# A change to a kernel

A Trainium2 kernel in Tile. Each change is traced through the code before it is run; then its result is given, and at the end why.

## The inputs

From the reference program:

~~~python
D_MODEL = 1024
BATCH = 1
SEQ = 2048
DEPTH = 1
HEAD_DIM = 64
SB_HEADS = 8
SB_WIDTH = SB_HEADS * HEAD_DIM
DIFF_HEADS = 4
DIFF_QK_WIDTH = DIFF_HEADS * 2 * HEAD_DIM
DIFF_V_DIM = 2 * HEAD_DIM
DIFF_WIDTH = DIFF_HEADS * DIFF_V_DIM
BLOCK_Q = 128
NORM_EPS = 1e-6
SPLIT_SIZES = (SB_WIDTH, SB_WIDTH, SB_WIDTH, SB_WIDTH,
               DIFF_QK_WIDTH, DIFF_QK_WIDTH, DIFF_WIDTH, DIFF_WIDTH,
               D_MODEL, D_MODEL)
IN_COLS = sum(SPLIT_SIZES)
kernel_name = "stickbreak_diffattn_gated_hybrid"
_drawn_inputs = setup_inputs
def setup_inputs(seed: int = 0) -> dict:
    key = jax.random.key(seed)
    ks = jax.random.split(key, 14)
    f32 = jnp.float32
    nrm = lambda k, shape, s: jax.random.normal(k, shape, f32) * s
    return {
        "x": nrm(ks[0], (BATCH, SEQ, D_MODEL), 1.0),
        "pre_norm_g": 1.0 + nrm(ks[1], (DEPTH, D_MODEL), 0.02),
        "w_in": nrm(ks[2], (DEPTH, D_MODEL, IN_COLS), D_MODEL ** -0.5),
        "b_gate": nrm(ks[3], (DEPTH, 2 * D_MODEL), 0.02),
        "lambda_q1": nrm(ks[4], (DEPTH, HEAD_DIM), 0.1),
        "lambda_k1": nrm(ks[5], (DEPTH, HEAD_DIM), 0.1),
        "lambda_q2": nrm(ks[6], (DEPTH, HEAD_DIM), 0.1),
        "lambda_k2": nrm(ks[7], (DEPTH, HEAD_DIM), 0.1),
        "subln_g": 1.0 + nrm(ks[8], (DEPTH, DIFF_V_DIM), 0.02),
        "w_o_sb": nrm(ks[9], (DEPTH, SB_WIDTH, D_MODEL), SB_WIDTH ** -0.5),
        "w_o_diff": nrm(ks[10], (DEPTH, DIFF_WIDTH, D_MODEL), DIFF_WIDTH ** -0.5),
        "w_out": nrm(ks[11], (DEPTH, D_MODEL, D_MODEL), D_MODEL ** -0.5),
        "post_norm_g": 1.0 + nrm(ks[12], (DEPTH, D_MODEL), 0.02),
    }
def setup_inputs(seed=0):
    import zlib
    import numpy as np
    out = dict(_drawn_inputs(seed))
    spreads = {}
    factors = {'b_gate': 8.0,
     'lambda_k1': 3.14,
     'lambda_q2': 3.304,
     'subln_g': 4.951,
     'post_norm_g': 4.086}
    for name, (base, spread) in spreads.items():
        noise = np.random.default_rng([zlib.crc32(name.encode()), seed]).standard_normal(out[name].shape)
        drawn = base * np.exp(spread * noise) if base else spread * noise
        out[name] = __import__('jax').numpy.asarray(drawn.astype(out[name].dtype))
    for name, factor in factors.items():
        out[name] = (out[name] * factor).astype(out[name].dtype)
    return out
~~~

## The kernel

This version passes the check below.

~~~python
from contextlib import ExitStack
import concourse.bass as bass
import concourse.tile as tile
from concourse import mybir
from concourse.masks import make_identity
from concourse._compat import with_exitstack
F32 = mybir.dt.float32
F32R = mybir.dt.float32r
BF16 = mybir.dt.bfloat16
F16 = mybir.dt.float16
I32 = mybir.dt.int32
AF = mybir.ActivationFunctionType
ALU = mybir.AluOpType
AX = mybir.AxisListType
PSUM = bass.MemoryType.PSUM
DRAM = bass.MemoryType.DRAM
P = 128
S = 2048
DM = 1024
NC = DM // P
HALF = 1024
CH = 512
CQ = 256
NPAIR = 4
NDIFF = 4
EPS = 1e-6
LATER = 150
LATER_AV = 50
LEAD = -1
AHEAD = 2
PACE = "S"
ORDER = ("Skkvvqq", "kkvvSqq", "kkvvSzzqq")
EACH = 4
HBANKS = (("S", "T"), ("S", "T"))
XTAGS = (("V",) * 4, ("row",) * 4)
SIDES = ((2, 2, 2, 2, 2, 2, 2, 6), (1, 1, 1, 2, 3, 3, 4, 5))
SCALE = 0.125
LAMBDA_INIT = 0.2
SLOPES = [2.0 ** (-8.0 * (h + 1) / NDIFF) for h in range(NDIFF)]
BIG = 1e30
OFF = dict(sb_q=0, sb_k=512, sb_v=1024, sb_z=1536, df_q=2048, df_k=2560, df_v=3072, df_z=3584, g=4096)
def key_chunks(L):
    out = []
    for c in range(0, L, HALF):
        end = min(L, c + HALF)
        while c < end:
            rest = end - c
            w = rest - 256 if CH < rest < CH + 256 else min(CH, rest)
            out.append((c, w))
            c += w
    return out
@with_exitstack
def hybrid_layer(ctx: ExitStack, tc: tile.TileContext, x, pre_g, w_in, b_gate, lq1, lk1, lq2, lk2, subln_g, w_o_sb, w_o_df, w_out, post_g, out):
    nc = tc.nc
    x2, out2, w2 = x[0], out[0], w_in[0]
    const = ctx.enter_context(tc.tile_pool(name="const", bufs=1))
    dram = ctx.enter_context(tc.tile_pool(name="dram", bufs=1, space=DRAM))
    hpool = ctx.enter_context(tc.tile_pool(name="hpool", bufs=2))
    small = ctx.enter_context(tc.tile_pool(name="small", bufs=2))
    psS = ctx.enter_context(tc.tile_pool(name="psS", bufs=3, space=PSUM))
    psT = ctx.enter_context(tc.tile_pool(name="psT", bufs=2, space=PSUM))
    psO = ctx.enter_context(tc.tile_pool(name="psO", bufs=1, space=PSUM))
    psP = ctx.enter_context(tc.tile_pool(name="psP", bufs=2, space=PSUM))
    ident = const.tile([P, P], F32, name="ident")
    make_identity(nc, ident)
    tc.cur_priority += 1000
    gpre = const.tile([P, NC], F32, name="gpre")
    bg = const.tile([P, 16], F32, name="bg")
    sg08 = const.tile([P, 1], F32, name="sg08")
    with nc.allow_non_contiguous_dma(reason="small vectors"):
        with tc.high_priority():
            nc.sync.dma_start(gpre, pre_g[0].rearrange("(c p) -> p c", p=P))
        nc.sync.dma_start(bg, b_gate[0].rearrange("(c p) -> p c", p=P))
        nc.sync.dma_start(sg08, subln_g[0].rearrange("(p o) -> p o", o=1))
    nc.vector.tensor_scalar_mul(sg08, sg08, 1.0 - LAMBDA_INIT)
    neglam = const.tile([P, 1], F32, name="neglam")
    tc.cur_priority -= 1000
    k_dram = [dram.tile([P, HALF], F32R, name=f"k_dram{i}") for i in range(16)]
    v_dram = [dram.tile([P, 8, P], F32R, name=f"v_dram{i}") for i in range(8)]
    vd_dram = [dram.tile([P, 8, P], F32R, name=f"vd_dram{i}") for i in range(2 * NDIFF)]
    zb_dram = [dram.tile([P, S], F32, name=f"zb_dram{i}") for i in range(NPAIR)]
    z_dram = [dram.tile([P, S], F32, name=f"z_dram{i}") for i in range(NDIFF)]
    g_dram = [dram.tile([P, S], F32, name=f"g_dram{i}") for i in range(16)]
    uh_dram = [dram.tile([P, S], F32R, name=f"uh_dram{i}") for i in range(8)]
    ul_dram = [dram.tile([P, S], F32R, name=f"ul_dram{i}") for i in range(8)]
    vcarry = const.tile([P, NPAIR], F32, name="vcarry")
    nc.vector.memset(vcarry, 0.0)
    def rsqrt(v, n, name):
        y = small.tile([P, 8], I32, name=f"{name}_y", tag="rs_y")[:, :n]
        t = small.tile([P, 8], F32, name=f"{name}_t", tag="rs_t")[:, :n]
        nc.vector.tensor_scalar(y, v.bitcast(I32), 1, None, ALU.logical_shift_right)
        nc.vector.tensor_scalar(y, y, -1.0, 1597463007.0, ALU.mult, ALU.add)
        yf = y.bitcast(F32)
        for _ in range(3):
            nc.vector.tensor_mul(t, yf, yf)
            nc.vector.scalar_tensor_tensor(t, t, -0.5, v, ALU.mult, ALU.mult)
            nc.vector.scalar_tensor_tensor(yf, t, 1.5, yf, ALU.add, ALU.mult)
        return yf
    class lane:
        def __init__(self, off):
            self.off = off
        def __enter__(self):
            tc.cur_priority = tc.cur_priority + self.off
        def __exit__(self, *e):
            tc.cur_priority = tc.cur_priority - self.off
    def copy(dst, src):
        nc.sync.dma_start(dst.bitcast(F32), src.bitcast(F32))
    def split_w(src, hi, lo, raw, engine):
        nc.sync.dma_start(raw, src)
        nc.gpsimd.tensor_scalar(hi, raw, 1.0, 0.0, ALU.mult, ALU.add)
        engine.tensor_sub(lo, raw, hi.bitcast(F32))
    ULO = nc.gpsimd
    WLO = nc.gpsimd
    early_w = {}
    pace = {"fill": [], "att": []}
    def mark(kind, ins):
        if kind in PACE:
            pace["att"].append(ins.ins)
    def pace_products():
        fill, att = pace["fill"], pace["att"]
        for f in range(0, len(fill), EACH):
            ins, seen = fill[f]
            at = min(len(att) * f // len(fill) - AHEAD, seen - 1)
            if at >= 0:
                tc.add_manual_dep(ins, att[at].name, mybir.DependencyInfo(mybir.DependencyClass.NoSync, mybir.DependencyReason.DATA), reason="pace")
        fill.clear()
        att.clear()
    def load_w(col, name):
        if col in early_w:
            return early_w.pop(col)
        hi = wpool.tile([P, 8, P], F32R, name=f"{name}_hi", tag="w_hi")
        lo = wpool.tile([P, 8, P], F32R, name=f"{name}_lo", tag="w_lo")
        src = w2[:, col:col + P].rearrange("(c p) n -> p c n", p=P)
        for k in range(2):
            cs = slice(4 * k, 4 * k + 4)
            split_w(src[:, cs, :], hi[:, cs, :], lo[:, cs, :], wpool.tile([P, 4, P], F32, name=f"{name}_raw{k}", tag="raw"), WLO)
        return hi, lo
    def mm3(ps, w, r, cs):
        n, last = 0, 3 * len(cs) - 1
        for c in cs:
            for a, b in ((w[0], r[0]), (w[0], r[1]), (w[1], r[0])):
                pace["fill"].append((nc.tensor.matmul(ps, a[:, c, :], b[c], start=n == 0, stop=n == last).ins, len(pace["att"])))
                n += 1
    BUFS = {"K": 6, "V": 6, "Q": 8, "row": 8, "Th": 2, "Tl": 3, "vt": 1, "dv": 1, "zs": 2, "u": 2, "bm": 1, "bd": 1}
    apool = None
    def T(shape, dt, name, tag):
        return apool.tile(shape, dt, name=name, tag=tag, bufs=BUFS[tag])
    def load_lambda():
        lv = T([P, 4, 64], F32, "lv", "vt")
        for i, a in enumerate((lq1, lk1, lq2, lk2)):
            nc.sync.dma_start(lv[:, i, :], a.to_broadcast((P, 64)))
        ls = small.tile([P, 8], F32, name="ls", tag="rs_t")
        lscr = T([P, 64], F32, "lscr", "dv")
        for i in range(2):
            nc.vector.tensor_tensor_reduce(lscr, lv[:, 2 * i, :], lv[:, 2 * i + 1, :], scale=1.0, scalar=0.0, op0=ALU.mult, op1=ALU.add, accum_out=ls[:, i:i + 1])
        nc.scalar.activation(ls[:, 2:4], ls[:, 0:2], AF.Sigmoid)
        nc.scalar.activation(ls[:, 4:6], ls[:, 0:2], AF.Sigmoid, scale=-1.0)
        nc.vector.reciprocal(ls[:, 4:6], ls[:, 4:6])
        nc.vector.tensor_mul(ls[:, 2:4], ls[:, 2:4], ls[:, 4:6])
        nc.vector.tensor_sub(neglam, ls[:, 3:4], ls[:, 2:3])
        nc.vector.tensor_scalar_add(neglam, neglam, -LAMBDA_INIT)
    hT = {}
    def load_x(hf, gl, tags):
        t0 = hf * HALF + gl * CH
        ss = small.tile([P, 8], F32, name=f"xss_{hf}_{gl}", tag="xss")
        xs = []
        sqs = [T([P, CH], F32, f"xsq_{hf}_{gl}_{m}", ("vt", "dv")[m]) for m in range(2)]
        for r in range(4):
            xt = T([P, DM], F32, f"x_{hf}_{gl}_{r}", tags[r])
            nc.sync.dma_start(xt, x2[t0 + r * P:t0 + (r + 1) * P, :])
            for m in range(2):
                nc.scalar.activation(sqs[m], xt[:, m * CH:(m + 1) * CH], AF.Square, accum_out=ss[:, 4 * m + r:4 * m + r + 1])
            xs.append(xt)
        for r2 in (slice(0, 2), slice(2, 4)):
            v = small.tile([P, 2], F32, name=f"xv_{hf}_{gl}_{r2.start}", tag="xv")
            nc.vector.tensor_add(v, ss[:, r2], ss[:, 4 + r2.start:4 + r2.stop])
            nc.vector.tensor_scalar(v, v, 1.0 / DM, EPS, ALU.mult, ALU.add)
            rstd = rsqrt(v, 2, f"xr_{hf}_{gl}_{r2.start}")
            for k, xt in enumerate(xs[r2]):
                nc.vector.tensor_scalar_mul(xt, xt, rstd[:, k:k + 1])
        return xs
    def build_h(hf, gl, xs):
        hh = hpool.tile([P, NC, CH], F32R, name=f"hh_{hf}_{gl}", tag="hh")
        hl = hpool.tile([P, NC, CH], F32R, name=f"hl_{hf}_{gl}", tag="hl")
        for c in range(NC):
            tag = HBANKS[hf][c % len(HBANKS[hf])]
            pool = {"pj": psP, "S": psS, "T": psT}[tag]
            ps = pool.tile([P, CH], F32, name=f"hps_{hf}_{gl}_{c}", tag=tag)
            with lane(LATER):
                for r in range(4):
                    nc.tensor.transpose(ps[:, r * P:(r + 1) * P], xs[r][:, c * P:(c + 1) * P], ident)
            nc.scalar.activation(hh[:, c, :], ps, AF.Copy, scale=gpre[:, c:c + 1])
            nc.vector.scalar_tensor_tensor(hl[:, c, :], ps, gpre[:, c:c + 1], hh[:, c, :].bitcast(F32), ALU.mult, ALU.subtract)
        hT[hf, gl] = [[t[:, c, :] for c in range(NC)] for t in (hh, hl)]
    def proj_ps(w, hf, gl, name):
        ps = psP.tile([P, CH], F32, name=name, tag="pj")
        with lane(LATER):
            mm3(ps, w, hT[hf, gl], range(NC))
        return ps
    def with_first(hf, tiles, store, tag, name):
        out_ = []
        for i, (t, d) in enumerate(zip(tiles, store)):
            if hf:
                t0 = T(list(t.shape), F32R, f"{name}{i}", tag)
                copy(t0, d)
                out_.append((t0, t))
            else:
                copy(d, t)
                out_.append((t,))
        return out_
    def proj_k(st, col, hf, idx, name):
        w = load_w(col, f"{name}_w")
        ka = T([P, HALF], F32R, f"{name}_a", "K")
        kb = T([P, HALF], F32R, f"{name}_b", "K")
        for gl in range(2):
            ps = proj_ps(w, hf, gl, f"{name}_ps{gl}")
            cs = slice(gl * CH, (gl + 1) * CH)
            nc.scalar.activation(ka[0:64, cs], ps[0:64], AF.Copy)
            nc.vector.tensor_sub(ka[64:128, cs], ps[0:64], ka[0:64, cs].bitcast(F32))
            nc.scalar.activation(kb[64:128, cs], ps[64:128], AF.Copy)
            nc.vector.tensor_sub(kb[0:64, cs], ps[64:128], kb[64:128, cs].bitcast(F32))
            if gl:
                st["K"] = with_first(hf, (ka, kb), k_dram[idx:idx + 2], "K", f"{name}_0")
            yield
    def proj_q(st, col, hf, scale, name):
        w = load_w(col, f"{name}_w")
        q = st["Q"] = [[None, None], [None, None]]
        for gl in range(2):
            ps = proj_ps(w, hf, gl, f"{name}_ps{gl}")
            q1s = [T([P, CH], F32R, f"{name}_1_{gl}_{hd}", "Q") for hd in range(2)]
            q2 = T([P, CH], F32R, f"{name}_2_{gl}", "Q")
            for hd in range(2):
                own, other = (slice(0, 64), slice(64, 128)) if hd == 0 else (slice(64, 128), slice(0, 64))
                q1 = q1s[hd]
                nc.scalar.activation(q1[own], ps[own], AF.Copy, scale=scale)
                if scale == 1.0:
                    nc.vector.tensor_sub(q2[own], ps[own], q1[own].bitcast(F32))
                else:
                    nc.vector.scalar_tensor_tensor(q2[own], ps[own], scale, q1[own].bitcast(F32), ALU.mult, ALU.subtract)
                copy(q1[other], q1[own])
                q[hd][gl] = (q1, q2[own])
            yield
    def proj_z(hf, gl, w, name):
        ps = proj_ps(w, hf, gl, name)
        sg = T([P, CH], F32, f"{name}_sg", "dv")
        nc.scalar.activation(sg, ps, AF.Sigmoid)
        zs = T([P, CH], F32, f"{name}_zs", "zs")
        nc.vector.tensor_mul(zs, ps, sg)
        return zs
    def side(hf):
        def z(d):
            w = load_w(OFF["df_z"] + d * P, f"zd{hf}{d}_w")
            for gl in range(2):
                t0 = hf * HALF + gl * CH
                zs = proj_z(hf, gl, w, f"zd{hf}{d}{gl}")
                nc.sync.dma_start(z_dram[d][:, t0:t0 + CH], zs)
                yield
        def g(k):
            w = load_w(OFF["g"] + k * P, f"g{hf}{k}_w")
            for gl in range(2):
                t0 = hf * HALF + gl * CH
                ps = proj_ps(w, hf, gl, f"g{hf}{k}{gl}")
                zs = T([P, CH], F32, f"g{hf}{k}{gl}_s", "zs")
                nc.scalar.activation(zs, ps, AF.Identity, bias=bg[:, k:k + 1])
                nc.sync.dma_start(g_dram[k][:, t0:t0 + CH], zs)
                yield
        return [z(d) for d in range(NDIFF)] + [g(k) for k in range(16)]
    def sb_project(p, hf):
        n = f"s{hf}{p}"
        st = {}
        def v():
            w = load_w(OFF["sb_v"] + p * P, f"{n}v_w")
            V = [T([P, 8, P], F32R, f"{n}v_{hd}", "V") for hd in range(2)]
            for gl in range(2):
                ps = proj_ps(w, hf, gl, f"{n}v_ps{gl}")
                vt = T([P, CH], F32, f"{n}vt{gl}", "vt")
                nc.scalar.activation(vt, ps, AF.Copy)
                dv = T([P, CH], F32, f"{n}dv{gl}", "dv")
                nc.vector.tensor_sub(dv[:, 0:1], vcarry[:, p:p + 1], vt[:, 0:1])
                nc.vector.tensor_sub(dv[:, 1:], vt[:, 0:CH - 1], vt[:, 1:])
                nc.vector.tensor_copy(vcarry[:, p:p + 1], vt[:, CH - 1:])
                pt = psP.tile([P, 4, P], F32, name=f"{n}vps{gl}", tag="pj")
                with lane(LATER):
                    for b in range(4):
                        nc.tensor.transpose(pt[:, b, :], dv[:, b * P:(b + 1) * P], ident)
                b0 = gl * 4
                for hd in range(2):
                    hi, lo = (slice(0, 64), slice(64, 128)) if hd == 0 else (slice(64, 128), slice(0, 64))
                    src = pt[:, :, hd * 64:(hd + 1) * 64]
                    nc.scalar.activation(V[hd][:, b0:b0 + 4, hi], src, AF.Copy)
                    nc.vector.tensor_sub(V[hd][:, b0:b0 + 4, lo], src, V[hd][:, b0:b0 + 4, hi].bitcast(F32))
                if gl:
                    st["V"] = with_first(hf, V, v_dram[2 * p:2 * p + 2], "V", f"{n}v0_")
                yield
        def z():
            w = load_w(OFF["sb_z"] + p * P, f"{n}z_w")
            for gl in range(2):
                t0 = hf * HALF + gl * CH
                zs = proj_z(hf, gl, w, f"{n}z{gl}")
                nc.sync.dma_start(zb_dram[p][:, t0:t0 + CH], zs)
                yield
        return [proj_q(st, OFF["sb_q"] + p * P, hf, 1.0, f"{n}q"), proj_k(st, OFF["sb_k"] + p * P, hf, 2 * p, f"{n}k"), v(), z()], st
    def store_u(u, idx, t0, name):
        uh = T([P, CH], F32R, f"{name}_uh", "Th")
        ul = T([P, CH], F32R, f"{name}_ul", "Tl")
        nc.scalar.activation(uh, u, AF.Copy)
        ULO.tensor_sub(ul, u, uh.bitcast(F32))
        copy(uh_dram[idx][:, t0:t0 + CH], uh)
        copy(ul_dram[idx][:, t0:t0 + CH], ul)
    def qk(ps, K, q, qs, c0, ww, hd):
        own = slice(64 * hd, 64 * hd + 64)
        nc.tensor.matmul(ps[:, :ww], q[0][:, qs], K[c0 // HALF][:, c0 % HALF:c0 % HALF + ww], start=True, stop=False)
        mark("S", nc.tensor.matmul(ps[:, :ww], q[1][:, qs], K[c0 // HALF][own, c0 % HALF:c0 % HALF + ww], start=False, stop=True))
    def qk_part(part, ps, K, q, qs, c0, ww, hd, last):
        own = slice(64 * hd, 64 * hd + 64) if part else slice(0, P)
        mark("S", nc.tensor.matmul(ps[:, :ww], q[part][:, qs], K[c0 // HALF][own, c0 % HALF:c0 % HALF + ww], start=part == 0, stop=last))
    def sb_group(p, hf, hd, gl, K, V, q, u):
        n = f"a{hf}{p}{hd}{gl}"
        G = 2 * hf + gl
        O = psO.tile([P, CH], F32, name=f"{n}_O", tag="O")
        prev = None
        for kc in range(G, -1, -1):
            R = [T([P, 2, CH], F32, f"{n}_R{kc}{k}", "row") for k in range(2)]
            for r in range(4):
                w = P * (r + 1) if kc == G else CH
                ww = max(w, 256)
                qs = slice(r * P, (r + 1) * P)
                ps = psS.tile([P, CH], F32, name=f"{n}_S{kc}{r}", tag="S")
                qk(ps, K, q, qs, kc * CH, ww, hd)
                bg_ = T([P, 2, CH], F32, f"{n}_b{kc}{r}", "row")
                b, g = bg_[:, 0, :w], bg_[:, 1, :w]
                nc.scalar.activation(b, ps[:, :w], AF.Sigmoid, scale=SCALE)
                if kc == G:
                    nc.gpsimd.affine_select(b[:, qs], b[:, qs], pattern=[[-1, P]], compare_op=ALU.is_gt, fill=0.0, base=0, channel_multiplier=1)
                nc.gpsimd.tensor_scalar(g, b, -1.0, 1.0, ALU.mult, ALU.add)
                init = 0.0 if kc == G else prev[r // 2][:, r % 2, 0:1]
                nc.vector.tensor_tensor_scan(R[r // 2][:, r % 2, :w][:, ::-1], g[:, ::-1], b[:, ::-1], init, ALU.mult, ALU.subtract)
            prev = R
            for j in range(4):
                r0 = j if kc == G else 0
                pt = psT.tile([P, CH], F32, name=f"{n}_T{kc}{j}", tag="T")
                for r in range(r0, 4):
                    mark("T", nc.tensor.transpose(pt[:, r * P:(r + 1) * P], R[r // 2][:, r % 2, j * P:(j + 1) * P], ident))
                hi = T([P, CH], F32R, f"{n}_h{kc}{j}", "Th")
                lo = T([P, CH], F32R, f"{n}_l{kc}{j}", "Tl")
                c0, m0 = r0 * P, min(r0 * P, 256)
                if m0 < c0:
                    nc.gpsimd.memset(hi[:, m0:c0].bitcast(F32), 0.0)
                    nc.gpsimd.memset(lo[:, m0:c0].bitcast(F32), 0.0)
                nc.scalar.activation(hi[:, c0:], pt[:, c0:], AF.Copy)
                nc.vector.tensor_sub(lo[:, c0:], pt[:, c0:], hi[:, c0:].bitcast(F32))
                lhs = V[kc // 2][:, (kc % 2) * 4 + j, :]
                with lane(LATER_AV):
                    nc.tensor.matmul(O[:, m0:], lhs, hi[:, m0:], start=kc == G and j == 0, stop=False)
                    mark("O", nc.tensor.matmul(O[:, m0:], lhs, lo[:, m0:], start=False, stop=kc == 0 and j == 3))
            yield 0.7 if kc == G else 1
        own, other = (slice(0, 64), slice(64, 128)) if hd == 0 else (slice(64, 128), slice(0, 64))
        nc.scalar.activation(u[own], O[other], AF.Copy)
        nc.vector.tensor_add(u[own], O[own], u[own])
    def sb_attend(p, hf, st):
        us = [T([P, CH], F32, f"u{hf}{p}{gl}", "u") for gl in range(2)]
        zs = zb_dram[p][:, hf * HALF:(hf + 1) * HALF]
        early = p + 1 < NPAIR
        if early:
            zt = T([P, 2, CH], F32, f"uz{hf}{p}", "bm")
            nc.sync.dma_start(zt, zs)
        for hd in range(2):
            for gl in range(2):
                yield from sb_group(p, hf, hd, gl, st["K"][hd], st["V"][hd], st["Q"][hd][gl], us[gl])
        for gl in range(2):
            t0 = hf * HALF + gl * CH
            if early:
                z = zt[:, gl, :]
            else:
                z = T([P, CH], F32, f"uz{hf}{p}{gl}", "Tl")
                nc.sync.dma_start(z, zs[:, gl * CH:(gl + 1) * CH])
            nc.vector.tensor_mul(us[gl], us[gl], z)
            store_u(us[gl], p, t0, f"us{hf}{p}{gl}")
    def df_project(d, hf):
        n = f"d{hf}{d}"
        st = {}
        def v():
            w = load_w(OFF["df_v"] + d * P, f"{n}v_w")
            V = [T([P, 8, P], F32R, f"{n}v_{e}", "V") for e in range(2)]
            for gl in range(2):
                ps = proj_ps(w, hf, gl, f"{n}v_ps{gl}")
                vt = T([P, CH], F32, f"{n}vt{gl}", "vt")
                nc.scalar.activation(vt, ps, AF.Copy)
                pt = psP.tile([P, 4, P], F32, name=f"{n}vps{gl}", tag="pj")
                with lane(LATER):
                    for b in range(4):
                        nc.tensor.transpose(pt[:, b, :], vt[:, b * P:(b + 1) * P], ident)
                bs = slice(gl * 4, gl * 4 + 4)
                nc.scalar.activation(V[0][:, bs, :], pt, AF.Copy)
                nc.vector.tensor_sub(V[1][:, bs, :], pt, V[0][:, bs, :].bitcast(F32))
                if gl:
                    st["V"] = with_first(hf, V, vd_dram[2 * d:2 * d + 2], "V", f"{n}v0_")
                yield
        return [proj_q(st, OFF["df_q"] + d * P, hf, SCALE, f"{n}q"), proj_k(st, OFF["df_k"] + d * P, hf, 8 + 2 * d, f"{n}k"), v()], st
    def df_row(d, hf, ii, st, bias, l1):
        n = f"f{hf}{d}"
        K, Q = st["K"], st["Q"]
        bm, bd = bias
        i = 8 * hf + ii
        L = P * (i + 1)
        gl, qs = ii // 4, slice((ii % 4) * P, (ii % 4 + 1) * P)
        units = [(c, min(HALF, L - c)) for c in range(0, L, HALF)]
        l2 = small.tile([P, 4], F32, name=f"{n}_l2_{ii}", tag="dl2")
        rows = [[T([P, HALF], F32, f"{n}_row{m}{k}_{ii}", "row") for k in range(len(units))] for m in range(2)]
        mxs = [small.tile([P, 8], F32, name=f"{n}_mx{m}_{ii}", tag="mx") for m in range(2)]
        ck = key_chunks(L)
        for ci, (c0, w) in enumerate(ck):
            pss = [psS.tile([P, CH], F32, name=f"{n}_S{ii}{m}{ci}", tag="S") for m in range(2)]
            for part in range(2):
                for m in range(2):
                    qk_part(part, pss[m], K[m], Q[m][gl], qs, c0, max(w, 256), m, part == 1)
            for m in range(2):
                b0 = S - P - P * i + c0
                own = P if ci == len(ck) - 1 else 0
                pieces = [(0, w - own, bm[:, b0:b0 + w - own], ci)] if w > own else []
                if own:
                    pieces.append((w - P, P, bd, 6))
                for p0, pw, bias_, col in pieces:
                    nc.vector.tensor_tensor_reduce(rows[m][(c0 + p0) // HALF][:, (c0 + p0) % HALF:(c0 + p0) % HALF + pw], pss[m][:, p0:p0 + pw], bias_, scale=1.0, scalar=-3e38, op0=ALU.add, op1=ALU.max, accum_out=mxs[m][:, col:col + 1])
        n_mx = len(ck) - (ck[-1][1] == P)
        for m in range(2):
            mx = mxs[m]
            if n_mx:
                nc.vector.tensor_reduce(mx[:, 5:6], mx[:, :n_mx], axis=AX.X, op=ALU.max)
                nc.vector.tensor_scalar(mx[:, 7:8], mx[:, 5:6], mx[:, 6:7], -1.0, ALU.max, ALU.mult)
            else:
                nc.vector.tensor_scalar(mx[:, 7:8], mx[:, 6:7], -1.0, None, ALU.mult)
        one = l1[:, ii:ii + 1]
        sums = [[one, l2[:, 0:1]]] if len(units) == 1 else [[l2[:, 2:3], l2[:, 0:1]], [l2[:, 3:4], l2[:, 1:2]]]
        for k, (c, w) in enumerate(units):
            for m in range(2):
                nc.scalar.activation(rows[m][k][:, :w], rows[m][k][:, :w], AF.Exp, bias=mxs[m][:, 7:8], accum_out=sums[k][m])
        if len(units) == 2:
            nc.vector.tensor_add(one, l2[:, 2:3], l2[:, 3:4])
            nc.vector.tensor_add(l2[:, 0:1], l2[:, 0:1], l2[:, 1:2])
        nc.vector.reciprocal(l2[:, 0:1], l2[:, 0:1])
        nc.vector.scalar_tensor_tensor(l2[:, 0:1], one, l2[:, 0:1], neglam, ALU.mult, ALU.mult)
        for k, (c, w) in enumerate(units):
            nc.vector.scalar_tensor_tensor(rows[0][k][:, :w], rows[1][k][:, :w], l2[:, 0:1], rows[0][k][:, :w], ALU.mult, ALU.add)
        return rows[0]
    def df_pair(d, hf, ii, st, rows, O):
        n = f"f{hf}{d}"
        V = st["V"]
        i = 8 * hf + ii
        for j0 in range(0, i, 2):
            pt = psT.tile([P, CH], F32, name=f"{n}_T{ii}{j0}", tag="T")
            edge = j0 + 1 == i
            for jj in range(2):
                for b in range(2):
                    if not (edge and jj == 1 and b == 0):
                        mark("T", nc.tensor.transpose(pt[:, (2 * jj + b) * P:(2 * jj + b + 1) * P], rows[b][(j0 + jj) // 8][:, (j0 + jj) % 8 * P:((j0 + jj) % 8 + 1) * P], ident))
            hi = T([P, CH], F32R, f"{n}_h{ii}{j0}", "Th")
            lo = T([P, CH], F32R, f"{n}_l{ii}{j0}", "Tl")
            if edge:
                nc.gpsimd.memset(hi[:, 2 * P:3 * P].bitcast(F32), 0.0)
                nc.gpsimd.memset(lo[:, 2 * P:3 * P].bitcast(F32), 0.0)
            for cs in (slice(0, 2 * P), slice(3 * P, 4 * P)) if edge else (slice(0, CH),):
                nc.scalar.activation(hi[:, cs], pt[:, cs], AF.Copy)
                nc.vector.tensor_sub(lo[:, cs], pt[:, cs], hi[:, cs].bitcast(F32))
            for jj in range(2):
                j = j0 + jj
                vh, vl = (V[e][j // 8][:, j % 8, :] for e in range(2))
                ms = slice(2 * jj * P, 2 * (jj + 1) * P)
                for e, (a, r) in enumerate(((vh, hi), (vh, lo), (vl, hi))):
                    mark("O", nc.tensor.matmul(O, a, r[:, ms], start=j == 0 and e == 0, stop=j == i and e == 2))
    def df_attend(d, hf, st):
        n = f"f{hf}{d}"
        bm = T([P, S - P], F16, f"{n}_bm", "bm")
        bd = T([P, P], BF16, f"{n}_bd", "bd")
        for k in range(2):
            bi = T([P, HALF], I32, f"{n}_bi{k}", "row")
            nc.gpsimd.iota(bi, pattern=[[1, HALF]], base=P - S + k * HALF, channel_multiplier=-1)
            w = HALF - k * P
            nc.gpsimd.tensor_scalar(bm[:, k * HALF:k * HALF + w], bi[:, :w], SLOPES[d], 0.0, ALU.mult, ALU.add)
        nc.gpsimd.tensor_scalar(bd, bi[:, HALF - P:], SLOPES[d], 0.0, ALU.mult, ALU.add)
        nc.gpsimd.affine_select(bd, bd, pattern=[[-1, P]], compare_op=ALU.is_ge, fill=-BIG, base=0, channel_multiplier=1)
        l1 = small.tile([P, 8], F32, name=f"{n}_l1", tag="dl1")
        for gl in range(2):
            t0 = hf * HALF + gl * CH
            u = T([P, CH], F32, f"{n}_u{gl}", "u")
            nc.sync.dma_start(u, z_dram[d][:, t0:t0 + CH])
            O = psO.tile([P, CH], F32, name=f"{n}_O{gl}", tag="O")
            rows = []
            for ii in range(4 * gl, 4 * gl + 4):
                rows.append(df_row(d, hf, ii, st, (bm, bd), l1))
                if ii % 2:
                    df_pair(d, hf, ii, st, rows, O[:, (ii % 4 - 1) * P:(ii % 4 + 1) * P])
                    rows = []
                yield 8 * hf + ii + 1
            ot = T([P, CH], F32, f"{n}_ot{gl}", "vt")
            nc.scalar.activation(ot, O, AF.Copy)
            po = psT.tile([P, CH], F32, name=f"{n}_UO{gl}", tag="T")
            ss = small.tile([P, 4], F32, name=f"{n}_ss{gl}", tag="dss")
            for b in range(4):
                nc.tensor.transpose(po[:, b * P:(b + 1) * P], ot[:, b * P:(b + 1) * P], ident)
            o = T([P, CH], F32, f"{n}_o{gl}", "dv")
            for b in range(4):
                nc.scalar.activation(o[:, b * P:(b + 1) * P], po[:, b * P:(b + 1) * P], AF.Square, accum_out=ss[:, b:b + 1])
            v = small.tile([P, 4], F32, name=f"{n}_v{gl}", tag="dv_")
            nc.vector.tensor_mul(v, l1[:, 4 * gl:4 * gl + 4], l1[:, 4 * gl:4 * gl + 4])
            nc.vector.tensor_scalar_mul(v, v, EPS)
            nc.vector.scalar_tensor_tensor(v, ss, 1.0 / P, v, ALU.mult, ALU.add)
            rstd = rsqrt(v, 4, f"{n}_r{gl}")
            for b in range(4):
                nc.vector.tensor_scalar_mul(o[:, b * P:(b + 1) * P], po[:, b * P:(b + 1) * P], rstd[:, b:b + 1])
            pt = psT.tile([P, CH], F32, name=f"{n}_UT{gl}", tag="T")
            for b in range(4):
                nc.tensor.transpose(pt[:, b * P:(b + 1) * P], o[:, b * P:(b + 1) * P], ident)
            nc.vector.scalar_tensor_tensor(u, pt, sg08, u, ALU.mult, ALU.mult)
            store_u(u, 4 + d, t0, f"{n}us{gl}")
    def load_wo():
        tiles = []
        for m in range(2):
            lo = hpool.tile([P, NC, CH], F32R, name=f"wol{m}", tag="hl")
            hi = hpool.tile([P, NC, CH], F32R, name=f"woh{m}", tag="hh")
            cs = slice(m * CH, (m + 1) * CH)
            for c in range(NC):
                src = (w_o_sb, w_o_df)[c // 4][0][(c % 4) * P:(c % 4 + 1) * P, cs]
                split_w(src, hi[:, c, :], lo[:, c, :], T([P, CH], F32, f"wo_raw{m}{c}", "Q"), nc.vector)
            tiles.append((hi, lo))
        return tiles
    def load_wout():
        out_ = []
        for m in range(2):
            parts = [[None] * NC, [None] * NC]
            for k in range(2):
                for e in (1, 0):
                    for h in range(2):
                        t = T([P, 2, CH], F32R, f"wt{m}{k}{e}{h}", ("KV"[k], "row")[m])
                        parts[e][4 * k + 2 * h:4 * k + 2 * h + 2] = [t[:, c, :] for c in range(2)]
            for c in range(NC):
                split_w(w_out[0][c * P:(c + 1) * P, m * CH:(m + 1) * CH], parts[0][c], parts[1][c], T([P, CH], F32, f"wt_raw{m}{c}", "Q"), nc.vector)
            out_.append(parts)
        return out_
    def load_u(q):
        t0 = q * CQ
        parts = []
        for e, store in enumerate((uh_dram, ul_dram)):
            ts_ = [T([P, 4, CQ], F32R, f"u{q}{e}{k}", "KV"[e]) for k in range(2)]
            parts.append([ts_[c // 4][:, c % 4, :] for c in range(8)])
            for c in range(8):
                copy(parts[e][c], store[c][:, t0:t0 + CQ])
        return parts
    def merge(q, wo):
        U = load_u(q)
        t0 = q * CQ
        if q % 2:
            mh, ml = ([T([P, 2, CQ], F32R, f"m{q}{part}{k}", "Q") for k in range(4)] for part in range(2))
        else:
            mh, ml = ([wpool.tile([P, 4, CQ], F32R, name=f"m{q}{part}{k}", tag=("w_hi", "w_lo")[part]) for k in range(2)] for part in range(2))
        mh, ml = ([t[:, c, :] for t in ts_ for c in range(t.shape[1])] for ts_ in (mh, ml))
        for db in range(8):
            n = f"y{q}{db}"
            w = [t[:, :, (db % 4) * P:(db % 4 + 1) * P] for t in wo[db // 4]]
            ps = psP.tile([P, 2, CQ], F32, name=n, tag="pj")
            gt = T([P, 2, CQ], F32, f"{n}g", "zs")
            for br in range(2):
                nc.sync.dma_start(gt[:, br, :], g_dram[8 * br + db][:, t0:t0 + CQ])
                with lane(LATER):
                    mm3(ps[:, br, :], w, U, range(4 * br, 4 * br + 4))
            nc.scalar.activation(gt, gt, AF.Sigmoid)
            nc.vector.tensor_mul(gt, ps, gt)
            nc.gpsimd.tensor_add(gt[:, 0, :], gt[:, 0, :], gt[:, 1, :])
            nc.scalar.activation(mh[db], gt[:, 0, :], AF.Copy)
            nc.vector.tensor_sub(ml[db], gt[:, 0, :], mh[db].bitcast(F32))
        return mh, ml
    def finish(q, M, wt, pgb):
        t0 = q * CQ
        for tb in range(CQ // P):
            rs = slice(t0 + tb * P, t0 + (tb + 1) * P)
            ss = small.tile([P, 2], F32, name=f"oss{q}{tb}", tag="oss")
            xrs, ors = [], []
            for m in range(2):
                cs = slice(m * CH, (m + 1) * CH)
                xr = T([P, CH], F32, f"xr{q}{tb}{m}", "Th")
                nc.sync.dma_start(xr, x2[rs, cs])
                ps = psS.tile([P, CH], F32, name=f"o{q}{tb}{m}", tag="S")
                i = 0
                for c in range(NC):
                    for a, b in ((0, 0), (0, 1), (1, 0)):
                        nc.tensor.matmul(ps, M[a][c][:, tb * P:(tb + 1) * P], wt[m][b][c], start=i == 0, stop=i == 3 * NC - 1)
                        i += 1
                sq = T([P, CH], F32, f"osq{q}{tb}{m}", "vt")
                orow = T([P, CH], F32, f"or{q}{tb}{m}", "Tl")
                nc.scalar.activation(sq, ps, AF.Square, accum_out=ss[:, m:m + 1])
                nc.vector.tensor_mul(orow, ps, pgb[m])
                xrs.append(xr)
                ors.append(orow)
            v = small.tile([P, 1], F32, name=f"ov{q}{tb}", tag="ov")
            nc.vector.tensor_add(v, ss[:, 0:1], ss[:, 1:2])
            nc.vector.tensor_scalar(v, v, 1.0 / DM, EPS, ALU.mult, ALU.add)
            rstd = rsqrt(v, 1, f"orr{q}{tb}")
            for m in range(2):
                nc.vector.scalar_tensor_tensor(xrs[m], ors[m], rstd, xrs[m], ALU.mult, ALU.add)
                nc.sync.dma_start(out2[rs, m * CH:(m + 1) * CH], xrs[m])
    with tc.tile_pool(name="wpool", bufs=2, reuse_waits="tile") as wpool, tc.tile_pool(name="att", bufs=1, reuse_waits="tile") as apool:
        xs = [load_x(0, gl, XTAGS[gl]) for gl in range(2)]
        for c in (OFF["sb_q"], OFF["sb_k"]):
            early_w[c] = load_w(c, f"first_w{c}")
        build_h(0, 0, xs[0])
        heads = [(hf, sb, i) for hf in range(2) for sb in (1, 0) for i in range(4)]
        project = lambda hf, sb, i: (sb_project if sb else df_project)(i, hf)
        def do(f):
            count[f] = count.get(f, 0) + 1
            next(f)
            if count[f] == 2:
                next(f, None)
        count = {}
        steps, st = project(*heads[0])
        for f in steps[:2]:
            do(f)
        build_h(0, 1, xs[1])
        for f in (*steps[:2], *(f for f in steps[2:] for _ in range(2))):
            do(f)
        sides = side(0)
        for k, (hf, sb, i) in enumerate(heads):
            nxt = heads[k + 1] if k + 1 < len(heads) else None
            turn = nxt and nxt[0] != hf
            if k == 2:
                load_lambda()
            mine = [f for f in sides[:SIDES[hf][k % 8]] for _ in range(2)]
            del sides[:SIDES[hf][k % 8]]
            fill, st2 = [], None
            if nxt and not turn:
                steps, st2 = project(*nxt)
                named = dict(zip("qkvz", steps))
                for c in ORDER[sb + nxt[1]]:
                    n = len(mine) if c == "S" else 1 if c == "s" else 0
                    fill += mine[:n]
                    del mine[:n]
                    if c in named:
                        fill.append(named[c])
                assert not mine
            else:
                fill = mine[:-4] + [mine[-4], mine[-2]] * 2
            total = 8 * hf + 4.8 if sb else sum(range(8 * hf + 1, 8 * hf + 9))
            n_fill, done, at = len(fill), 0, 0.0
            if turn:
                x0 = load_x(1, 0, XTAGS[0])
            pace["fill"].clear()
            for w in (sb_attend if sb else df_attend)(i, hf, st):
                at += w
                while done < n_fill and done < LEAD + n_fill * at / total:
                    do(fill[done])
                    done += 1
            for f in fill[done:]:
                do(f)
            pace_products()
            if turn:
                assert not sides
                build_h(1, 0, x0)
                steps, st2 = project(*nxt)
                for f in steps[:2]:
                    do(f)
                build_h(1, 1, load_x(1, 1, XTAGS[1]))
                for f in (*steps[:2], *(f for f in steps[2:] for _ in range(2))):
                    do(f)
                sides = side(1)
            st = st2
        assert not sides
        wo = load_wo()
        M = merge(0, wo)
        wt = load_wout()
        pgb = [T([P, CH], F32, f"pgb{m}", "u") for m in range(2)]
        for m in range(2):
            nc.sync.dma_start(pgb[m], post_g[:, m * CH:(m + 1) * CH].to_broadcast((P, CH)))
        for q in range(S // CQ):
            M2 = merge(q + 1, wo) if q + 1 < S // CQ else None
            finish(q, M, wt, pgb)
            M = M2
_INS = ["x", "pre_norm_g", "w_in", "b_gate", "lambda_q1", "lambda_k1", "lambda_q2", "lambda_k2", "subln_g", "w_o_sb", "w_o_diff", "w_out", "post_norm_g"]
_OUTS = [((1, 2048, 1024), "float32")]
def kernel(**inputs):
    import numpy as _np
    import concourse.bacc as _bacc
    import concourse.tile as _tile
    from concourse import mybir as _mybir
    from concourse.bass_utils import run_bass_kernel_spmd as _run
    nc = _bacc.Bacc("TRN2", target_bir_lowering=False, num_devices=1)
    arrays, args = {}, []
    for name in _INS:
        a = _np.ascontiguousarray(inputs[name])
        arrays[f"in_{name}_dram"] = a
        args.append(nc.dram_tensor(f"in_{name}_dram", a.shape, _mybir.dt.from_np(a.dtype), kind="ExternalInput").ap())
    for i, (shape, dtype) in enumerate(_OUTS):
        dt = _mybir.dt.from_np(_np.dtype(dtype))
        args.append(nc.dram_tensor(f"out_{i}_dram", shape, dt, kind="ExternalOutput").ap())
    with _tile.TileContext(nc, schedule_with_timeline_sim=True) as tc:
        hybrid_layer(tc, *args)
    r = _run(nc, [arrays], core_ids=[0])
    got = tuple(r.results[0][f"out_{i}_dram"] for i in range(len(_OUTS)))
    return got[0]
~~~

## The check

Each version is built for the chip and then run in the instruction-level simulator with its race detector on. The run must end, and the outputs must be finite and agree with the reference within bounds. A version can fail by a data race, a semaphore race, a deadlock, NaN or inf, wrong values, a read of memory that it has not written, or a refusal by the build. The simulator fills memory that was never written with NaN and refuses most reads of bytes that still belong to an earlier tile. Tile gives a tile its slot at its first write; tiles of one tag take their slots in the order in which the code first writes them, while other ready work may be reordered; a deadlock over slots is found when the kernel is built.

## Change 1, to the kernel above

~~~diff
--- before.py
+++ after.py
@@ -26,11 +26,18 @@
 EPS = 1e-6
 LATER = 150
 LATER_AV = 50
+LATER_DF = 200
+LATER_T = 0
+LATER_S = 0
 LEAD = -1
 AHEAD = 2
 PACE = "S"
 ORDER = ("Skkvvqq", "kkvvSqq", "kkvvSzzqq")
 EACH = 4
+LATER_X = 0
+FIRST = 3
+WARM = 24
+FBANKS = ("S", "T", "S", "T", "S", "O", "pj")
 HBANKS = (("S", "T"), ("S", "T"))
 XTAGS = (("V",) * 4, ("row",) * 4)
 SIDES = ((2, 2, 2, 2, 2, 2, 2, 6), (1, 1, 1, 2, 3, 3, 4, 5))
@@ -160,7 +167,7 @@
         nc.vector.tensor_sub(neglam, ls[:, 3:4], ls[:, 2:3])
         nc.vector.tensor_scalar_add(neglam, neglam, -LAMBDA_INIT)
     hT = {}
-    def load_x(hf, gl, tags):
+    def load_x(hf, gl, tags, first=False):
         t0 = hf * HALF + gl * CH
         ss = small.tile([P, 8], F32, name=f"xss_{hf}_{gl}", tag="xss")
         xs = []
@@ -169,7 +176,11 @@
             xt = T([P, DM], F32, f"x_{hf}_{gl}_{r}", tags[r])
             nc.sync.dma_start(xt, x2[t0 + r * P:t0 + (r + 1) * P, :])
             for m in range(2):
-                nc.scalar.activation(sqs[m], xt[:, m * CH:(m + 1) * CH], AF.Square, accum_out=ss[:, 4 * m + r:4 * m + r + 1])
+                part, total = xt[:, m * CH:(m + 1) * CH], ss[:, 4 * m + r:4 * m + r + 1]
+                if first and m:
+                    nc.vector.tensor_tensor_reduce(sqs[m], part, part, scale=1.0, scalar=0.0, op0=ALU.mult, op1=ALU.add, accum_out=total)
+                else:
+                    nc.scalar.activation(sqs[m], part, AF.Square, accum_out=total)
             xs.append(xt)
         for r2 in (slice(0, 2), slice(2, 4)):
             v = small.tile([P, 2], F32, name=f"xv_{hf}_{gl}_{r2.start}", tag="xv")
@@ -177,14 +188,18 @@
             nc.vector.tensor_scalar(v, v, 1.0 / DM, EPS, ALU.mult, ALU.add)
             rstd = rsqrt(v, 2, f"xr_{hf}_{gl}_{r2.start}")
             for k, xt in enumerate(xs[r2]):
-                nc.vector.tensor_scalar_mul(xt, xt, rstd[:, k:k + 1])
+                if first and k == 0:
+                    nc.scalar.activation(xt, xt, AF.Copy, scale=rstd[:, k:k + 1])
+                else:
+                    nc.vector.tensor_scalar_mul(xt, xt, rstd[:, k:k + 1])
         return xs
     def build_h(hf, gl, xs):
         hh = hpool.tile([P, NC, CH], F32R, name=f"hh_{hf}_{gl}", tag="hh")
         hl = hpool.tile([P, NC, CH], F32R, name=f"hl_{hf}_{gl}", tag="hl")
         for c in range(NC):
-            tag = HBANKS[hf][c % len(HBANKS[hf])]
-            pool = {"pj": psP, "S": psS, "T": psT}[tag]
+            banks = FBANKS if hf == 0 and gl == 0 else HBANKS[hf]
+            tag = banks[c % len(banks)]
+            pool = {"pj": psP, "S": psS, "T": psT, "O": psO}[tag]
             ps = pool.tile([P, CH], F32, name=f"hps_{hf}_{gl}_{c}", tag=tag)
             with lane(LATER):
                 for r in range(4):
@@ -413,7 +428,8 @@
             pss = [psS.tile([P, CH], F32, name=f"{n}_S{ii}{m}{ci}", tag="S") for m in range(2)]
             for part in range(2):
                 for m in range(2):
-                    qk_part(part, pss[m], K[m], Q[m][gl], qs, c0, max(w, 256), m, part == 1)
+                    with lane(LATER_S):
+                        qk_part(part, pss[m], K[m], Q[m][gl], qs, c0, max(w, 256), m, part == 1)
             for m in range(2):
                 b0 = S - P - P * i + c0
                 own = P if ci == len(ck) - 1 else 0
@@ -453,7 +469,8 @@
             for jj in range(2):
                 for b in range(2):
                     if not (edge and jj == 1 and b == 0):
-                        mark("T", nc.tensor.transpose(pt[:, (2 * jj + b) * P:(2 * jj + b + 1) * P], rows[b][(j0 + jj) // 8][:, (j0 + jj) % 8 * P:((j0 + jj) % 8 + 1) * P], ident))
+                        with lane(LATER_T):
+                            mark("T", nc.tensor.transpose(pt[:, (2 * jj + b) * P:(2 * jj + b + 1) * P], rows[b][(j0 + jj) // 8][:, (j0 + jj) % 8 * P:((j0 + jj) % 8 + 1) * P], ident))
             hi = T([P, CH], F32R, f"{n}_h{ii}{j0}", "Th")
             lo = T([P, CH], F32R, f"{n}_l{ii}{j0}", "Tl")
             if edge:
@@ -467,7 +484,8 @@
                 vh, vl = (V[e][j // 8][:, j % 8, :] for e in range(2))
                 ms = slice(2 * jj * P, 2 * (jj + 1) * P)
                 for e, (a, r) in enumerate(((vh, hi), (vh, lo), (vl, hi))):
-                    mark("O", nc.tensor.matmul(O, a, r[:, ms], start=j == 0 and e == 0, stop=j == i and e == 2))
+                    with lane(LATER_DF):
+                        mark("O", nc.tensor.matmul(O, a, r[:, ms], start=j == 0 and e == 0, stop=j == i and e == 2))
     def df_attend(d, hf, st):
         n = f"f{hf}{d}"
         bm = T([P, S - P], F16, f"{n}_bm", "bm")
@@ -599,10 +617,15 @@
                 nc.vector.scalar_tensor_tensor(xrs[m], ors[m], rstd, xrs[m], ALU.mult, ALU.add)
                 nc.sync.dma_start(out2[rs, m * CH:(m + 1) * CH], xrs[m])
     with tc.tile_pool(name="wpool", bufs=2, reuse_waits="tile") as wpool, tc.tile_pool(name="att", bufs=1, reuse_waits="tile") as apool:
-        xs = [load_x(0, gl, XTAGS[gl]) for gl in range(2)]
+        warm = psO.tile([P, CH], F32, name="warm", tag="O")
+        for k in range(WARM):
+            nc.tensor.matmul(warm[:, :P], ident, ident, start=True, stop=True)
+        xs = [load_x(0, 0, XTAGS[0], True)]
         for c in (OFF["sb_q"], OFF["sb_k"]):
             early_w[c] = load_w(c, f"first_w{c}")
         build_h(0, 0, xs[0])
+        with lane(LATER_X):
+            xs.append(load_x(0, 1, XTAGS[1]))
         heads = [(hf, sb, i) for hf in range(2) for sb in (1, 0) for i in range(4)]
         project = lambda hf, sb, i: (sb_project if sb else df_project)(i, hf)
         def do(f):
@@ -612,10 +635,10 @@
                 next(f, None)
         count = {}
         steps, st = project(*heads[0])
-        for f in steps[:2]:
+        for f in steps[:FIRST]:
             do(f)
         build_h(0, 1, xs[1])
-        for f in (*steps[:2], *(f for f in steps[2:] for _ in range(2))):
+        for f in (*steps[:FIRST], *(f for f in steps[FIRST:] for _ in range(2))):
             do(f)
         sides = side(0)
         for k, (hf, sb, i) in enumerate(heads):
~~~

### Trace

1. Hunks in order.
 - Constants: LATER_DF, LATER_T, LATER_S, LATER_X, FIRST = 3, WARM = 24 and FBANKS.
 - `load_x`: with `first`, half of the squares move to VectorE and one of each two scalings moves to ScalarE (tags vt, dv, V).
 - `build_h`: for (0, 0) the banks cycle S, T, S, T, S, O, pj.
 - `df_row` and `df_pair`: three `lane` wrappers change priorities only.
 - Main block: 24 warm-up matmuls go into a psO tile; the second `load_x` moves behind `build_h(0, 0)`; `steps[:FIRST]` replaces `steps[:2]` at the head, in two places.

2. Warm-up. `warm = psO.tile([P, CH], F32, name="warm", tag="O")`, then `nc.tensor.matmul(warm[:, :P], ident, ident, start=True, stop=True)`. Operands are 128x128 F32 in SBUF and the output is 512 bytes per partition in one bank. `ident` is written by `make_identity(nc, ident)` before. All 24 are on TensorE, and nothing reads `warm`. The next O tile is the one at c=5 of `build_h(0, 0)`, which takes the slot once the warm-up is done. Nothing in the warm-up waits on a later tile.

3. `load_x(..., True)`. For m=1, `nc.vector.tensor_tensor_reduce(sqs[m], part, part, scale=1.0, scalar=0.0, op0=ALU.mult, op1=ALU.add, accum_out=total)` writes column 4+r of `ss`; for m=0 ScalarE writes column r. With r = 0..3 all eight columns are written before `nc.vector.tensor_add(v, ss[:, r2], ss[:, 4 + r2.start:4 + r2.stop])`. `sqs[1]` (dv) and `sqs[0]` (vt) are each full [P, 512]. The same values result as with Square and its accumulator. `nc.scalar.activation(xt, xt, AF.Copy, scale=rstd[:, k:k + 1])` uses a [P, 1] scale as `build_h` already does with `gpre[:, c:c + 1]`; the ACTIVATE formula `func(scale * in + bias)` on the Trainium skill's ScalarE page covers it.

4. FBANKS at (0, 0). c = 0..7 gives S, T, S, T, S, O, pj, S. The dictionary gains "O": psO, so every tag resolves. S has 3 slots and is used four times, so c=7 reuses the slot of c=0 after its two readers. PSUM pools sum to 3+2+1+2 = 8 banks, as before. Each tile is fully written by four transposes before the two reads.

5. Moved `load_x(0, 1)`. Its tags are four row tiles out of 8, plus vt and dv. It is written before `steps, st = project(*heads[0])` starts any generator, so the vt and dv tiles of `v()` come later in both tags. `build_h(0, 1, xs[1])` reads xs[1] after the append. The order in those tags holds together.

6. FIRST = 3. heads[0] is (0, 1, 0), so `sb_project` returns [q, k, v, z]. The first loop now runs q at gl=0, k at gl=0 and v at gl=0. Before, v began only after q and k had both run gl=1. Question: does `v()` find the weight slots it needs?

7. w_hi by hand. `wpool` has `bufs=2`, and `load_w` takes one w_hi and one w_lo tile. The loop `for c in (OFF["sb_q"], OFF["sb_k"]): early_w[c] = load_w(...)` fills slot 0 (q weights) and slot 1 (k weights). `proj_q` and `proj_k` pop these from `early_w`, so no new tile is taken. `v()` calls `w = load_w(OFF["sb_v"] + p * P, ...)`; column 1024 is not in `early_w`, so this is the third w_hi tile. Its first write needs the q weights (or k weights) to be released.

8. When is q's weight tile released? A release depends on all accessors of the tile. q uses `w` in `ps = proj_ps(w, hf, gl, ...)` for gl=0 and for gl=1. The gl=1 use belongs to the second loop, `for f in (*steps[:FIRST], ...)`, after `build_h(0, 1)`. The same is true of k. Both slots are thus held past v's gl=0 in the written order. Could the scheduler lift q's gl=1 products ahead of v's gl=0, since other ready work may be reordered?

9. The pj tag answers that. `proj_ps` takes `psP.tile([P, CH], F32, name=name, tag="pj")`, two slots. Written order of first writes in pj: hps c=6 of `build_h(0, 0)`, q ps0, k ps0, v ps0, v's transposed `pt` (vps0), q ps1, k ps1, v ps1. `build_h(0, 1)` uses only S and T and adds none. Tiles of one tag are first written in that order, so q ps1 cannot be first written before v ps0.

10. The cycle. v ps0's first matmul reads `w[0]` of v. v's w_hi first write waits for a slot from q's or k's weights. q's weights are freed only when the q ps1 products have run, and k's when the k ps1 products have run. Both ps1 tiles come behind v ps0 in pj. No edge can be broken by priority: LATER is added to all of these products alike, and it does not alter the order within a tag. The w_lo tag closes the same loop. In the old order, v's `load_w` stood behind q ps1 and k ps1, so the slots were free to be returned.

11. Could `early_w` or `raw` offer a way out? `early_w.pop(col)` only hands back existing tiles. `raw` has two slots, each freed after its split, so v's raw load may run, but `nc.gpsimd.tensor_scalar(hi, raw, ...)` has no `hi` slot to write. How `reuse_waits="tile"` works is not shown; it names waits for reuse and does not add a third buffer to `bufs=2`.

12. Remaining places. V: four x tiles plus two V tiles at v gl=0 make 6 of 6, which fits. vcarry is updated gl=0 then gl=1, as before. The zero lanes LATER_S, LATER_T and LATER_X change nothing; LATER_DF = 200 delays accumulating matmuls into O, and hi, lo and pt depend on them through Th and Tl slots in written order. No wrong data follows from these.

13. Weighing. The warm-up, the bank rotation and the split of the norm work close cleanly. The slot cycle between w_hi (two slots, q and k held) and pj (v ps0 ahead of q ps1) exists on every schedule and is met at build, before any simulation. The forecast is a deadlock over slots.

Verdict before the run: it deadlocks (chance of passing: 4 in 100).

### Result

The version deadlocked.

~~~text
DeadlockException: Deadlock detected!
Tile s00z_w_raw0_668 (needed by I-669, InstDMACopy from kernel.py::116) is waiting for a slot of tag 'raw' of pool 'wpool' (bufs=2); all of that tag's slots are held by s00v_w_raw0_451, s00v_w_raw1_455.
Tile s00v_w_hi_449 (needed by I-453, InstTensorScalarPtr from kernel.py::117) is waiting for a slot of tag 'w_hi' of pool 'wpool' (bufs=2); all of that tag's slots are held by first_w0_hi_251, first_w512_hi_261.
Tile a0000_h02_799 (needed by I-801, InstActivation from kernel.py::365) is waiting for a slot of tag 'Th' of pool 'att' (bufs=2); all of that tag's slots are held by a0000_h00_780, a0000_h01_790.
If the tiles on a line above must be live at the same time, raise bufs= for their tag or give some of them another tag.
  line 716, in kernel: with _tile.TileContext(nc, schedule_with_timeline_sim=True) as tc:
~~~

## Trying a fix

Steps 7 to 10 found it. `s00v_w_hi_449` is v's third weight tile; `first_w0_hi_251` and `first_w512_hi_261` are the q and k weights that hold both `w_hi` slots. The `raw` and `Th` lines follow from it. The first v weights need slots elsewhere, as in "K".

~~~diff
--- before.py
+++ after.py
@@ -133,9 +133,12 @@
         fill.clear()
         att.clear()
-    def load_w(col, name):
+    def load_w(col, name, spare=False):
         if col in early_w:
             return early_w.pop(col)
-        hi = wpool.tile([P, 8, P], F32R, name=f"{name}_hi", tag="w_hi")
-        lo = wpool.tile([P, 8, P], F32R, name=f"{name}_lo", tag="w_lo")
+        if spare:
+            hi, lo = (T([P, 8, P], F32R, f"{name}_{e}", "K") for e in ("hi", "lo"))
+        else:
+            hi = wpool.tile([P, 8, P], F32R, name=f"{name}_hi", tag="w_hi")
+            lo = wpool.tile([P, 8, P], F32R, name=f"{name}_lo", tag="w_lo")
         src = w2[:, col:col + P].rearrange("(c p) n -> p c n", p=P)
         for k in range(2):
@@ -622,6 +625,6 @@
             nc.tensor.matmul(warm[:, :P], ident, ident, start=True, stop=True)
         xs = [load_x(0, 0, XTAGS[0], True)]
-        for c in (OFF["sb_q"], OFF["sb_k"]):
-            early_w[c] = load_w(c, f"first_w{c}")
+        for c in (OFF["sb_q"], OFF["sb_k"], OFF["sb_v"]):
+            early_w[c] = load_w(c, f"first_w{c}", c == OFF["sb_v"])
         build_h(0, 0, xs[0])
         with lane(LATER_X):
~~~

The first v weights no longer wait for q or k, so v ps0 can run and free its pj slot. Both tiles are 4096 bytes per partition, the size of a K slot, so no space is added. K then holds two weights, two keys of head 0 and two of head 1, six of six, and the weights end with v ps1. The z weights wait only for q. A fault hidden behind the deadlock remains the main risk. Chance of passing: 88 in 100.

The patched version passed the check.

The run confirms that the patch cures the fault: the check passes with `FIRST = 3` kept; the patched version was not run on a chip. It gives up two spare K slots early on and moves v's load ahead of `build_h(0, 0)`. `s00v_w_hi_449` is the third tile of the tag `w_hi` and v's first, not v's third. The first v weights no longer wait for the products of q or k, but their `raw` pieces still wait for k's splits. "The z weights wait only for q" is false: the third `w_hi` tile may take whichever of the q and k slots is freed, and z's `raw` pieces also wait for v's splits.

## Why change 1 failed

The deciding rule is the stated one: tiles of one tag are first written in the order of the code. `pj` does not appear in the message; its part comes from the code and that rule. Before the change, `steps[:2]` and `steps[2:]` put the gl=1 products of q and k in front of v's load, so a weight slot could be freed before v asked for one.

On a chip. The build stops while the instructions are being ordered, so no program exists and nothing reaches a chip.

The trace in hindsight. The forecast of a deadlock was right. Steps 7 to 10 decided it and hold. Recounted: `pj` runs hps c=6, q ps0, k ps0, v ps0, vps0, q ps1, k ps1, v ps1; banks 3+2+1+2 = 8; V 4+2 = 6; S used at c = 0, 2, 4, 7.

Step 11's reading that the raw loads may run while `hi` has no slot agrees with the message, which shows both `raw` slots held by v. `w_lo` (step 10) is not in the message; its first write reads v's `hi`, so it stops behind that tile. Step 11 left `reuse_waits="tile"` open; the failing build shows that it frees no held slot here. The patched version passed with the warm-up, the bank rotation and the moved `load_x` in place, as step 13 expected of the first two.

To carry over. When a generator's start is moved ahead of other generators' second halves, count the tile slots held until those halves have run, then check whether a shared tag's write order puts the releasing instructions behind the newcomer.
